# A change to a kernel

A Trainium2 kernel in Tile. Each change is traced through the code before it is run; then its result is given, and at the end why.

## The inputs

From the reference program:

~~~python
D_MODEL = 2048
BATCH = 1
SEQ = 512
DEPTH = 1
MIX_WIDTH = D_MODEL
MLA_WIDTH = D_MODEL // 2
HGRN_WIDTH = MIX_WIDTH - MLA_WIDTH
MLA_HEADS = 8
MLA_V_DIM = MLA_WIDTH // MLA_HEADS
MLA_NOPE_DIM = 128
MLA_ROPE_DIM = 64
MLA_Q_RANK = D_MODEL // 4
MLA_KV_RANK = D_MODEL // 8
ROPE_BASE = 10000.0
Q_BLOCK = 128
HGRN_HEADS = 8
HGRN_KEY_DIM = 128
HGRN_VAL_DIM = HGRN_WIDTH // HGRN_HEADS
HGRN_QK_WIDTH = HGRN_HEADS * HGRN_KEY_DIM
HGRN_CHUNK = 64
D_FF = 4 * D_MODEL
NORM_EPS = 1e-6
N_MOD = 6
IN_WIDTH = MLA_Q_RANK + MLA_KV_RANK + MLA_ROPE_DIM + 3 * HGRN_QK_WIDTH + 2 * HGRN_WIDTH
kernel_name = "hymba_mla_hgrn2_adaln_encoder_layer"
_drawn_inputs = setup_inputs
def setup_inputs(seed: int = 0) -> dict:
    key = jax.random.key(seed)
    ks = jax.random.split(key, 24)
    f32 = jnp.float32
    def nrm(k, shape, fan_in, s=1.0):
        return jax.random.normal(k, shape, f32) * (s * fan_in ** -0.5)
    def gain(k, shape):
        return 1.0 + 0.05 * jax.random.normal(k, shape, f32)
    offs = jax.random.randint(ks[2], (BATCH, 1), 0, 1024, dtype=jnp.int32)
    positions = (jnp.arange(SEQ, dtype=jnp.int32)[None, :] + offs).astype(jnp.int32)
    return {
        "x": jax.random.normal(ks[0], (BATCH, SEQ, D_MODEL), f32),
        "c": jax.random.normal(ks[1], (BATCH, D_MODEL), f32),
        "positions": positions,
        "w_mod": nrm(ks[3], (DEPTH, D_MODEL, N_MOD * D_MODEL), D_MODEL, 0.5),
        "b_mod": 0.01 * jax.random.normal(ks[4], (DEPTH, N_MOD * D_MODEL), f32),
        "pre_mix_g": gain(ks[5], (DEPTH, D_MODEL)),
        "post_mix_g": gain(ks[6], (DEPTH, D_MODEL)),
        "pre_mlp_g": gain(ks[7], (DEPTH, D_MODEL)),
        "post_mlp_g": gain(ks[8], (DEPTH, D_MODEL)),
        "w_in": nrm(ks[9], (DEPTH, D_MODEL, IN_WIDTH), D_MODEL),
        "q_norm_g": gain(ks[10], (DEPTH, MLA_Q_RANK)),
        "kv_norm_g": gain(ks[11], (DEPTH, MLA_KV_RANK)),
        "w_uq": nrm(ks[12], (DEPTH, MLA_Q_RANK, MLA_HEADS * (MLA_NOPE_DIM + MLA_ROPE_DIM)), MLA_Q_RANK),
        "w_ukv": nrm(ks[13], (DEPTH, MLA_KV_RANK, MLA_HEADS * (MLA_NOPE_DIM + MLA_V_DIM)), MLA_KV_RANK),
        "hgrn_norm_g": gain(ks[14], (DEPTH, HGRN_VAL_DIM)),
        "hgrn_lb_logits_fwd": 0.1 * jax.random.normal(ks[15], (DEPTH + 1, HGRN_QK_WIDTH), f32),
        "hgrn_lb_logits_bwd": 0.1 * jax.random.normal(ks[16], (DEPTH + 1, HGRN_QK_WIDTH), f32),
        "w_out": nrm(ks[17], (DEPTH, MIX_WIDTH, D_MODEL), MIX_WIDTH),
        "w_up": nrm(ks[18], (DEPTH, D_MODEL, D_FF), D_MODEL),
        "w_down": nrm(ks[19], (DEPTH, D_FF, D_MODEL), D_FF),
    }
def setup_inputs(seed=0):
    import zlib
    import numpy as np
    out = dict(_drawn_inputs(seed))
    spreads = {}
    factors = {'b_mod': 3.315,
     'post_mix_g': 3.703,
     'pre_mlp_g': 3.606,
     'post_mlp_g': 3.915,
     'q_norm_g': 8.0,
     'kv_norm_g': 8.0,
     'hgrn_norm_g': 17.537,
     'hgrn_lb_logits_fwd': 3.898,
     'hgrn_lb_logits_bwd': 4.306}
    for name, (base, spread) in spreads.items():
        noise = np.random.default_rng([zlib.crc32(name.encode()), seed]).standard_normal(out[name].shape)
        drawn = base * np.exp(spread * noise) if base else spread * noise
        out[name] = __import__('jax').numpy.asarray(drawn.astype(out[name].dtype))
    for name, factor in factors.items():
        out[name] = (out[name] * factor).astype(out[name].dtype)
    return out
~~~

## The kernel

This version passes the check below. Parts that the changes do not touch are left out, as marked.

~~~python
from contextlib import ExitStack
import numpy as np
import concourse.bass as bass
import concourse.tile as tile
from concourse import mybir
from concourse.masks import make_identity
from concourse._compat import with_exitstack
F32 = mybir.dt.float32
F32R = mybir.dt.float32r
I32 = mybir.dt.int32
U8 = mybir.dt.uint8
AF = mybir.ActivationFunctionType
ALU = mybir.AluOpType
AX = mybir.AxisListType
PSUM = bass.MemoryType.PSUM
DRAM = bass.MemoryType.DRAM
P = 128
S = 512
NT = S // P
D = 2048
KD = D // P
FF = 8192
HEADS = 8
EPS = 1e-6
O_Q, O_KV, O_HQ, O_FF, O_FB, O_HI, O_HG = 0, 512, 832, 1856, 2880, 3904, 4928
SM_SCALE = 192.0 ** -0.5
LEVELS = [1, 2, 4, 8, 16, 32, 64]
MAGIC = 12582912.0
PRI = 35
def _pieces(value, n):
    out, rest = [], np.float64(value)
    for _ in range(n):
        p = np.array([rest], np.float32)
        p.view(np.uint32)[:] &= np.uint32(0xFFFFF000)
        out.append(float(p[0]))
        rest = rest - np.float64(p[0])
    return out
@with_exitstack
def encoder_layer(ctx: ExitStack, tc: tile.TileContext, a, out):
    nc = tc.nc
    def pool(name, bufs=1, **kw):
        return tc.tile_pool(name=name, bufs=bufs, reuse_waits="tile", **kw)
    def ap(t, off, dims):
        return bass.AP(t.tensor, t.offset + off, [list(t.ap[0])] + [list(d) for d in dims])
    const = ctx.enter_context(pool("const"))
    stream = ctx.enter_context(pool("stream", 3))
    small = ctx.enter_context(pool("small", 2))
    banks = {}
    def psum(n_mm, n_sd):
        if banks:
            banks["ctx"].close()
        banks["ctx"] = ExitStack()
        banks["mm"] = banks["ctx"].enter_context(pool("mm", n_mm, space=PSUM))
        banks["sd"] = banks["ctx"].enter_context(pool("sd", n_sd, space=PSUM))
# ... lines 55 to 58 left out
    w_mod, w_in, w_uq, w_ukv = a["w_mod"][0], a["w_in"][0], a["w_uq"][0], a["w_ukv"][0]
    w_out, w_up, w_down = a["w_out"][0], a["w_up"][0], a["w_down"][0]
    x2_d = dram.tile([S, D], F32, name="x2_d")
    def mmt(name):
        return banks["mm"].tile([P, 512], F32, tag="mm", name=name)
    def sdt(name):
        return banks["sd"].tile([P, 512], F32, tag="sd", name=name)
    ident = const.tile([P, P], F32, name="ident")
    make_identity(nc, ident)
    ones = const.tile([P, P], F32, name="ones")
    nc.vector.memset(ones, 1.0)
    eps = const.tile([P, 1], F32, name="eps")
    nc.vector.memset(eps, EPS)
    cols = const.tile([P, 96], F32, name="cols")
    cols2 = const.tile([P, 38], F32, name="cols2")
    cond = const.tile([P, KD], F32, name="cond")
    lbA = const.tile([P, 16], F32, name="lbA")
    lbN = const.tile([P, 16], F32, name="lbN")
    lbB = const.tile([P, 16], F32, name="lbB")
    hgb = const.tile([P, P], F32, name="hgb")
    cosT = const.tile([P, NT, 64], F32, name="cosT")
    sinT = const.tile([P, NT, 64], F32, name="sinT")
    hs = const.tile([P, KD], F32, name="hs")
    hb = const.tile([P, KD], F32, name="hb")
    hs2 = const.tile([P, KD], F32, name="hs2")
    hb2 = const.tile([P, KD], F32, name="hb2")
    def rows(v, lo, hi):
        return v[0, lo * P:hi * P].rearrange("(r p) -> r p", p=P)
    with pool("setup") as sp:
        stc = sp.tile([P, KD], F32, name="stc")
        nc.scalar.dma_start(stc, a["c"][0].rearrange("(p k) -> p k", k=KD))
        th = sp.tile([P, KD], F32, name="cth")
# ... lines 91 to 96 left out
    def lower_bounds(sp):
        st2 = sp.tile([P, P], F32, name="st2")
# ... lines 99 to 105 left out
        lb = sp.tile([P, 16], F32, name="lb")
        mx = sp.tile([P, 16], F32, name="lmx")
        e0 = sp.tile([P, 16], F32, name="le0")
        e1 = sp.tile([P, 16], F32, name="le1")
# ... lines 110 to 124 left out
    def rope_tables(sp):
        posi = sp.tile([P, NT], I32, name="posi")
        nc.scalar.dma_start(posi, a["positions"][0].rearrange("(t p) -> p t", p=P), allow_slow_non_contiguous=True)
        ifq = sp.tile([P, 32], F32, name="ifq")
        nc.scalar.dma_start(ifq, a["inv_freq"][0:1, :].partition_broadcast(P)[:, 0, :])
        posf = sp.tile([P, NT], F32, name="posf")
        nc.vector.tensor_copy(posf, posi)
        ang = sp.tile([P, NT, 32], F32, name="ang")
        nh = sp.tile([P, NT, 32], F32, name="nh")
        nl = sp.tile([P, NT, 32], F32, name="nl")
# ... lines 135 to 147 left out
        s1 = sp.tile([P, NT, 32], F32, name="s1")
        nc.scalar.activation(s1, ang, AF.Sin)
        sh = sp.tile([P, NT, 32], F32, name="shalf")
# ... lines 151 to 156 left out
    def load(pieces, nk, w, own=None):
        raw = own() if own else stream.tile([P, 1024], F32, tag="raw", name="raw", bufs=4)
        v = raw[:, :nk * w].rearrange("p (k n) -> p k n", k=nk)
        off = 0
        for src, n in pieces:
            dst = v[:, :, off:off + n]
            if src.shape[1] != nk:
                dst = dst[:, 0].rearrange("p (g c) -> p g c", g=2)
            nc.sync.dma_start(dst, src)
            off += n
        return raw, v
    def split(raw, n):
        H = stream.tile([P, 1024], F32R, tag="wH", name="wH")
        nc.scalar.copy(H[:, :n], raw[:, :n])
        L = stream.tile([P, 1024], F32R, tag="wL", name="wL", bufs=2)
        nc.vector.tensor_tensor(L[:, :n], raw[:, :n], H[:, :n].bitcast(F32), ALU.subtract)
        return H, L
    def wslice(w, k0, nk, c0, n):
        return w[k0 * P:(k0 + nk) * P, c0:c0 + n].rearrange("(k p) n -> p k n", p=P)
    def chunk(pieces, nk, w):
        with tc.high_priority(offset=PRI):
            raw, _ = load(pieces, nk, w)
            H, L = split(raw, nk * w)
        return [t[:, :nk * w].rearrange("p (k n) -> p k n", k=nk) for t in (H, L)]
    def mm3(o, s_h, s_l, m_h, m_l, first, last):
        nc.tensor.matmul(o, s_h, m_h, start=first, stop=False)
        nc.tensor.matmul(o, s_h, m_l, start=False, stop=False)
        nc.tensor.matmul(o, s_l, m_h, start=False, stop=last)
    def hl(h_out, l_out, src):
        nc.scalar.copy(h_out, src)
        nc.vector.tensor_tensor(l_out, src, h_out.bitcast(F32), ALU.subtract)
    def rstd(r, ss, n):
        nc.scalar.activation(r, ss, AF.Sqrt, bias=eps[:, 0:1], scale=1.0 / n)
        nc.vector.reciprocal(r, r)
    def interleave(units, n):
        for _ in range(n):
            if units:
                units.pop(0)()
    def mod_block(accs, spans, fin, own=None, pri=PRI):
# ... lines 196 to 198 left out
        def source(k0, nk):
            rows_ = w_mod.rearrange("(p k) n -> p k n", k=KD)[:, k0:k0 + nk]
            if nk > 1 or len(spans) == 1:
                return [(rows_[:, :, col:col + n], n) for col, n in spans]
            (c0, n), (c1, _) = spans
            return [(rows_[:, 0, c0:c0 + 2 * (c1 - c0)].rearrange("p (g c) -> p g c", g=2)[:, :, 0:n], 2 * n)]
        def step(c):
            def run():
                with tc.high_priority(offset=pri):
                    _, v = load(source(nk * c, nk), nk, w, own)
                    for k in range(nk):
                        kt = nk * c + k
                        if kt == 0:
                            st["acc"] = accs.tile([P, 1024], F32, tag="modacc", name="modacc", bufs=2)
                            nc.vector.tensor_scalar(st["acc"][:, :w], v[:, k, :], cond[:, 0:1], None, ALU.mult)
                        else:
                            nc.vector.scalar_tensor_tensor(st["acc"][:, :w], v[:, k, :], cond[:, kt:kt + 1],
                                                           st["acc"][:, :w], ALU.mult, ALU.add)
            return run
        def end():
            with tc.high_priority(offset=pri):
                fin(st["acc"])
        return [step(c) for c in range(KD // nk)] + [end]
    def to_cols(h_b, h_s, b_b, b_s, g):
        def fin(acc):
            ps = sdt("modc")
            n = h_b.shape[-1]
            for j in range(2 * n):
                nc.tensor.matmul(ps[:, j:j + 1], acc[:, j * P:(j + 1) * P], ones[:, 0:1], start=True, stop=True)
            nc.vector.tensor_tensor(h_b, ps[:, 0:n], b_b, ALU.add)
            nc.vector.tensor_tensor(h_s, ps[:, n:2 * n], b_s, ALU.add)
            nc.vector.scalar_tensor_tensor(h_s, h_s, 1.0, g, ALU.add, ALU.mult)
        return fin
    def to_row(dst, col, gv, gcol):
        def fin(acc):
            for o in (0, 512):
                bb = gp.tile([P, 512], F32, tag="modb", name="modb", bufs=1)
                nc.sync.dma_start(bb, a["b_mod"][0:1, col + o:col + o + 512].partition_broadcast(P)[:, 0, :])
                gb = gp.tile([P, 512], F32, tag="modg", name="modg", bufs=1)
                nc.sync.dma_start(gb, gv[0:1, gcol + o:gcol + o + 512].partition_broadcast(P)[:, 0, :])
                ps = sdt("modr")
                nc.tensor.matmul(ps, ones, acc[:, o:o + 512], start=True, stop=True)
                d = dst[:, o:o + 512]
                nc.vector.tensor_tensor(d, ps, bb, ALU.add)
                nc.vector.tensor_tensor(d, d, gb, ALU.mult)
        return fin
    def blk(t, i):
        return t[:, 4 * i:4 * i + 4]
    with ExitStack() as ph:
        hp = ph.enter_context(pool("hp"))
        hH = hp.tile([P, KD, S], F32R, name="hH")
        hL = hp.tile([P, KD, S], F32R, name="hL")
        hg = ph.enter_context(pool("hg"))
        masks = hg.tile([P, len(LEVELS), P], U8, name="masks")
        gt_t = {}
        def q_tile():
            return hg.tile([P, S], F32, tag="q", name="q", bufs=2)
        def z_tile():
            return hg.tile([P, 2, S], F32, tag="z", name="z", bufs=2)
        def v_tile():
            return hg.tile([P, NT, 256], F32, tag="v", name="v", bufs=2)
        def pair_pieces(kind, p, k0, nk):
            o1, o2 = (O_HQ, O_FF) if kind == "qf" else (O_FB, O_HI)
            return [(wslice(w_in, k0, nk, o1 + 256 * p, 256), 256), (wslice(w_in, k0, nk, o2 + 256 * p, 256), 256)]
        def group_pieces(gid, k0, nk):
            kind, p = gid
            if kind == "hg":
                return [(wslice(w_in, k0, nk, O_HG + 512 * p, 512), 512)], 512
            if kind == "ql":
                return [(wslice(w_in, k0, nk, O_Q, 512), 512)], 512
            if kind == "kv":
                return [(wslice(w_in, k0, nk, O_KV, 320), 320)], 320
            return pair_pieces(kind, p, k0, nk), 512
        def bank_mms(gid, n, o, kt, H, L, k, first, last):
            kind = gid[0]
            if kind in ("hg", "ql", "kv"):
                w = 320 if kind == "kv" else 512
                ts_ = slice(n * P, (n + 1) * P)
                mm3(o[:, :w], hH[:, kt, ts_], hL[:, kt, ts_], H[:, k, :], L[:, k, :], first, last)
            elif kind == "qf" or n < 2:
                ns = slice(n * P, (n + 1) * P)
                mm3(o, H[:, k, ns], L[:, k, ns], hH[:, kt, :], hL[:, kt, :], first, last)
            else:
                for t in (2 * n - 4, 2 * n - 3):
                    ts_ = slice(t * P, (t + 1) * P)
                    ov = o[:, (t % 2) * 256:(t % 2) * 256 + 256]
                    mm3(ov, hH[:, kt, ts_], hL[:, kt, ts_], H[:, k, 256:512], L[:, k, 256:512],
                        first and t % 2 == 0, last and t % 2 == 1)
        def group_mms(gid, pss, kt, H, L, k, first, last):
            for n in range(4):
                bank_mms(gid, n, pss[n], kt, H, L, k, first, last)
        def run_block(gid, k0, k1, units, per, steps=(), rate=0.0):
            credit = 0.0
            pss = [mmt(f"g{gid[0]}{gid[1]}_{n}") for n in range(4)]
            for kt in range(k0, k1, 2):
                pcs, w = group_pieces(gid, kt, 2)
                H, L = chunk(pcs, 2, w)
                interleave(units, per)
                for n in range(4):
                    for k in range(2):
                        bank_mms(gid, n, pss[n], kt + k, H, L, k, kt + k == k0, kt + k == k1 - 1)
                    credit += rate / 4
                    if credit >= 1:
                        credit -= 1
                        advance(steps)
            return pss
        def start_block(gid, k0, k1, units, per, tiles):
            hl_ = []
            for kt in range(k0, k1, 2):
                pcs, w = group_pieces(gid, kt, 2)
                hl_.append(chunk(pcs, 2, w))
                interleave(units, per)
            for n, d in enumerate(acc_dst(gid, tiles)):
                ps = mmt(f"s{gid[0]}_{n}")
                for kt in range(k0, k1):
                    H, L = hl_[(kt - k0) // 2]
                    bank_mms(gid, n, ps, kt, H, L, kt % 2, kt == k0, kt == k1 - 1)
                with tc.high_priority(offset=PRI):
                    if k0 == 0:
                        nc.scalar.copy(d, ps)
                    else:
                        nc.vector.tensor_tensor(d, d, ps, ALU.add)
        def acc_dst(gid, tiles):
            kind = gid[0]
            if kind == "hg":
                return [tiles[gid][:, t, :] for t in range(NT)]
            if kind == "qf":
                q0, q1, z0, z1 = tiles[gid]
                return [q0, q1, z0[:, 0, :], z1[:, 0, :]]
            z0, z1, v = tiles[gid]
            return [z0[:, 1, :], z1[:, 1, :], v[:, 0:2, :].rearrange("p a b -> p (a b)"),
                    v[:, 2:4, :].rearrange("p a b -> p (a b)")]
        def evac_direct(gid, pss, tiles):
            d = acc_dst(gid, tiles)
            ctx_ = tc.high_priority(offset=PRI)
            ctx_.__enter__()
            for n in range(4):
                if gid[0] == "qf" and n >= 2 or gid[0] == "bi" and n < 2:
                    nc.scalar.activation(d[n], pss[n], AF.Tanh, scale=0.5)
                else:
                    nc.scalar.copy(d[n], pss[n])
            ctx_.__exit__(None, None, None)
        def hgrn_head(hd, q, z, v, j, gate, raw):
            w = wk
            if raw:
                nc.scalar.activation(z, z, AF.Tanh, scale=0.5)
            KR = w.tile([P, 2, S], F32, tag="KR", name="KR")
            QP = w.tile([P, 2, S], F32, tag="QP", name="QP")
# ... lines 347 to 350 left out
            M = w.tile([P, S], F32, tag="M", name="M", bufs=2)
            nc.vector.tensor_tensor(M, KR[:, 0, :], KR[:, 1, :], ALU.add)
            def merged(t, h):
                return ap(t, 0, [[2 * h, S // (2 * h)], [S + h, 2], [1, h]])
            def take(h):
                M = w.tile([P, S], F32, tag="M", name="M", bufs=2)
                nc.scalar.copy(M.rearrange("p (x b i) -> p x b i", b=2, i=h), merged(KR, h))
                return M
            yield
            A = w.tile([P, NT, S], F32, tag="A", name="A")
            Adiag = ap(A, 0, [[S + P, NT], [1, P]])
            ps = sdt("hd")
            for t in range(NT):
                ts_ = slice(t * P, (t + 1) * P)
                nc.tensor.matmul(ps[:, ts_], M[:, ts_], q[:, ts_], start=True, stop=True)
            nc.scalar.copy(Adiag, ps.rearrange("p (t s) -> p t s", t=NT))
            M = take(1)
# ... lines 368 to 371 left out
            for h in LEVELS + [128, 256]:
                if h < 128:
                    ps = sdt("hl")
                    for t in range(NT):
                        ts_ = slice(t * P, (t + 1) * P)
                        nc.tensor.matmul(ps[:, ts_], M[:, ts_],
                                         ap(QP, t * P, [[2 * h, P // (2 * h)], [S + h, 2], [1, h]]),
                                         start=True, stop=True)
                elif h == 128:
                    ps = sdt("h128")
                    for t in range(0, NT, 2):
                        for b in range(2):
                            src, dst = (t, t + 1) if b == 0 else (t + 1, t)
                            o = ps[:, (t + b) * P:(t + b + 1) * P]
                            nc.tensor.matmul(o, KR[:, b, src * P:(src + 1) * P], QP[:, 1 - b, dst * P:(dst + 1) * P],
                                             start=True, stop=True)
                else:
                    for b in range(2):
                        ps = sdt("h256")
# ... lines 391 to 396 left out
                if h < 256:
                    kv, qv = merged(KR, h), merged(QP, h)
                    if h == 1:
                        KRE.tensor_tensor(kv, kv, ap(z, 1, [[2, np_], [S - 1, 2], [0, 1]]), ALU.mult)
                    else:
                        KRE.tensor_tensor(kv, kv, ap(T, 1, [[2, np_], [nblk - 1, 2], [0, h]]), ALU.mult)
                    Mn = take(2 * h) if h < 64 else None
                    if h == 1:
                        for d in range(2):
                            qh = QP[:, 1 - d, 1 - d::2]
                            nc.vector.tensor_tensor(qh, qh, z[:, d, d::2], ALU.mult)
                    else:
                        nc.vector.tensor_tensor(qv, qv, ap(T, nblk + 1, [[2, np_], [nblk - 1, 2], [0, h]]), ALU.mult)
                if h < 128:
                    odd = LEVELS.index(h) % 2
                    T2 = w.tile([P, 3, np_], F32, tag=f"T{2 + odd}", name="T2")
                    if h == 64:
                        gv = gate[:, :, (hd % 4) * P:(hd % 4 + 1) * P]
                        sg = w.tile([P, S], F32, tag="M", name="sg", bufs=2).rearrange("p (t e) -> p t e", t=NT)
# ... lines 416 to 419 left out
                    if h == 1:
                        zv = z.rearrange("p d (x i) -> p d x i", i=2)
                        nc.gpsimd.tensor_tensor(T2[:, 0:2, :], zv[:, :, :, 0], zv[:, :, :, 1], ALU.mult)
                        nc.gpsimd.tensor_tensor(T2[:, 2, :], zv[:, 0, :, 0], zv[:, 0, :, 1], ALU.mult)
                    else:
                        nc.gpsimd.tensor_tensor(T2, ap(T, 0, [[nblk, 3], [2, np_]]), ap(T, 1, [[nblk, 3], [2, np_]]),
                                                ALU.mult)
                    T = T2
# ... lines 428 to 430 left out
                    M = Mn
# ... lines 432 to 440 left out
            r_t = w.tile([P, S], F32, tag="M", name="rt", bufs=2).rearrange("p (t e) -> p t e", t=NT)
            ss = small.tile([P, NT], F32, tag="ss", name="ss")
# ... lines 443 to 450 left out
            for t in range(NT):
                nc.tensor.transpose(ps[:, t * P:(t + 1) * P], r_t[:, t, :], ident)
            hl(recH[:, :, hd, :], recL[:, :, hd, :], ps.rearrange("p (t s) -> p t s", t=NT))
            yield
        def hgrn_pair(p, tiles, raw):
            q0, q1, z0, z1 = tiles[("qf", p)]
            v = tiles[("bi", p)][2]
            g = [hgrn_head(2 * p + j, q, z, v, j, gt_t[p // 2], raw) for j, (q, z) in enumerate(((q0, z0), (q1, z1)))]
            for _ in range(11):
                next(g[0])
                yield
            for a in g[0]:
                next(g[1])
                yield
            yield from g[1]
        def advance(steps):
            for _ in steps:
                return
        def pair_tiles(kind, p, tiles):
            if kind == "qf":
                tiles[("qf", p)] = [q_tile(), q_tile(), z_tile(), z_tile()]
            else:
                tiles[("bi", p)] = tiles[("qf", p)][2:] + [v_tile()]
        tiles = {}
        with pool("start", side="right") as stp:
            xn = stp.tile([P, NT, D], F32, name="xn")
            diag = stp.tile([P, NT, P], F32, name="diag")
            ss = small.tile([P, NT], F32, tag="ssl", name="ssx")
            def mraw():
                return stp.tile([P, 1024], F32, tag="mraw", name="mraw", bufs=4)
            bounds = [0, 2, 4, 8, 12, 16]
            mod = []
            for i in range(5):
                k0, k1 = bounds[i], bounds[i + 1]
                w = (k1 - k0) * P
                ks = slice(k0, k1)
                mod.append(mod_block(hg, [(P * k0, w), (2048 + P * k0, w)],
                                     to_cols(hb[:, ks], hs[:, ks], b_sa[:, ks], b_ca[:, ks], g_mix[:, ks]), mraw,
                                     PRI if i else 0))
            ahead = [u for m in mod[1:] for u in m]
            pers = [3, 4, 2, 2, 0]
            cuts = [0, 2, 4, 6, 8]
            for t in range(NT):
                nc.sync.dma_start(xn[:, t, :], x_d[t * P:(t + 1) * P, :])
                for u in mod[0][cuts[t]:cuts[t + 1]]:
                    u()
# ... lines 497 to 515 left out
            g0 = hg.tile([P, NT, 512], F32, tag="gate", name="gate", bufs=2)
# ... lines 517 to 520 left out
            g1 = hg.tile([P, NT, 512], F32, tag="gate", name="gate", bufs=2)
            gt_t[1] = g1
            order = [("hg", 0), ("qf", 0), ("bi", 0)]
            res = [banks["mm"].tile([P, 512], F32, tag="res", name=f"res{t}", bufs=4) for t in range(NT)]
            for i in range(5):
                k0, k1 = bounds[i], bounds[i + 1]
                with tc.high_priority(offset=PRI):
                    for kt in range(k0, k1):
                        ps = sdt("xT")
                        for t in range(NT):
                            pt, xs = ps[:, t * P:(t + 1) * P], xn[:, t, kt * P:(kt + 1) * P]
                            if i == 0:
                                nc.tensor.matmul(pt, xs, diag[:, t, :], start=True, stop=True)
                            else:
                                nc.tensor.transpose(pt, xs, ident)
                        hv = stp.tile([P, S], F32, tag="hv", name="hv", bufs=2)
# ... lines 537 to 542 left out
                for kt in range(k0, k1, 2):
                    pcs, w = group_pieces(("hg", 1), kt, 2)
                    H, L = chunk(pcs, 2, w)
# ... lines 546 to 550 left out
            mk = stream.tile([P, 1024], F32, tag="raw", name="mkraw", bufs=4)
            mv = mk[:, :len(LEVELS) * P].bitcast(I32).rearrange("p (l t) -> p l t", l=len(LEVELS))
            nc.sync.dma_start(mv, a["masks"].rearrange("l s t -> s l t"))
            nc.gpsimd.tensor_copy(masks, mv)
            for t in range(NT):
                nc.scalar.copy(g1[:, t, :], res[t])
        psum(5, 3)
        with pool("trig", side="right") as tp:
            lower_bounds(tp)
            rope_tables(tp)
        recp = ctx.enter_context(pool("recp", side="right"))
        recH = recp.tile([P, NT, 8, P], F32R, name="recH")
        recL = recp.tile([P, NT, 8, P], F32R, name="recL")
# ... lines 564 to 569 left out
        KRE = nc.vector
        RATE = {'qf': 1.75, 'bi': 1.25, 'kv': 1, 'ql': 2}
        PER = {'qf': 0, 'bi': 2, 'kv': 1}
        steps = hgrn_pair(0, tiles, True)
        for p in range(1, 4):
            for kind in ("qf", "bi"):
                gid = (kind, p)
                pss = run_block(gid, 0, KD, units, PER[kind], steps, RATE[kind])
                pair_tiles(kind, p, tiles)
                evac_direct(gid, pss, tiles)
            for _ in steps:
                pass
# ... lines 582 to 584 left out
        krr = small.tile([P, NT, 64], F32, tag="krr", name="krr", bufs=1)
        def to_features(dst, dH, dL, gain, kt):
            ps = sdt("latT")
            for t in range(NT):
                nc.tensor.transpose(ps[:, t * P:(t + 1) * P], dst[t][:, kt * P:(kt + 1) * P], ident)
            nc.scalar.activation(dH[:, kt, :], ps, AF.Copy, scale=gain[:, kt:kt + 1])
            nc.vector.scalar_tensor_tensor(dL[:, kt, :], ps, gain[:, kt:kt + 1], dH[:, kt, :].bitcast(F32),
                                           ALU.mult, ALU.subtract)
        def last_pair(pair):
            yield from pair
            wk_ctx.close()
            front = fr_ctx.enter_context(pool("front", side="right"))
            for n, k in (("kvH", 2), ("kvL", 2), ("qlH", 4), ("qlL", 4)):
                lat[n] = front.tile([P, k, S], F32R, name=n)
            for kt in range(2):
                to_features(lat["kv"], lat["kvH"], lat["kvL"], gkv, kt)
                yield
        steps = last_pair(steps)
        for gid, w, rate in ((("kv", 0), 256, RATE["kv"]), (("ql", 0), 512, RATE["ql"])):
            pss = run_block(gid, 0, KD, units, PER["kv"], steps, rate)
            if w == 256:
                t4 = v_tile()
                dst = [t4[:, t, :] for t in range(NT)]
            else:
                t2 = [z_tile(), z_tile()]
                dst = [t2[t // 2][:, t % 2, :] for t in range(NT)]
            lat[gid[0]] = dst
            ss = small.tile([P, NT], F32, tag="ssl", name="ssl")
            with tc.high_priority(offset=PRI):
                for t in range(NT):
                    nc.scalar.activation(dst[t], pss[t][:, :w], AF.Square, accum_out=ss[:, t:t + 1])
                    if w == 256:
                        nc.vector.tensor_copy(krr[:, t, :], pss[t][:, 256:320])
                rstd(ss, ss, w)
                for t in range(NT):
                    nc.vector.tensor_scalar(dst[t], pss[t][:, :w], ss[:, t:t + 1], None, ALU.mult)
        for _ in steps:
            pass
        kvH, kvL, qlH, qlL = (lat[n] for n in ("kvH", "kvL", "qlH", "qlL"))
        for kt in range(4):
            to_features(lat["ql"], qlH, qlL, gq, kt)
        interleave(units, len(units))
    attp = ctx.enter_context(pool("attp"))
    atH = attp.tile([P, NT, 8, P], F32R, name="atH")
    atL = attp.tile([P, NT, 8, P], F32R, name="atL")
    with ExitStack() as ph:
        rop = ph.enter_context(pool("rop"))
        QS = rop.tile([P, HEADS, S], F32R, name="QS")
        KS = rop.tile([P, S], F32R, name="KS")
        KX = rop.tile([P, S], F32R, name="KX")
        def rotate(dst, src, t, n, tmp):
            c = cosT[:, t, :][:, None, :].broadcast_to([P, n, 64])
            nc.vector.tensor_tensor(dst, src, c, ALU.mult)
            for o in (0, 32):
                s_ = sinT[:, t, o:o + 32][:, None, :].broadcast_to([P, n, 32])
                nc.vector.tensor_tensor(tmp[:, :, o:o + 32], src[:, :, 32 - o:64 - o], s_, ALU.mult)
            nc.vector.tensor_tensor(dst, dst, tmp, ALU.add)
        hd_p = ph.enter_context(pool("heads", 2))
        wts, qk, vv, pt_t, pe_t = {}, {}, {}, {}, {}
        def kv_weights(pp):
            wts["kv", pp] = [t.rearrange("p k (h b c) -> p k h b c", h=2, b=2)
                             for t in chunk([(wslice(w_ukv, 0, 2, 512 * pp, 512), 512)], 2, 512)]
        def q_weights(pp):
            with tc.high_priority(offset=PRI):
                raw = stream.tile([P, 1024], F32, tag="raw", name="raw", bufs=4)
                rv = raw.rearrange("p (k h c) -> p k h c", k=4, h=2)
                src = w_uq.rearrange("(k p) (h c) -> p k h c", p=P, c=192)
                for j in range(2):
                    nc.sync.dma_start(rv[:, :, j, :], src[:, :, 2 * pp + j, 0:P])
                wts["q", pp] = [t.rearrange("p (k h c) -> p k h c", k=4, h=2) for t in split(raw, 1024)]
        def project_q(hd):
            pp, j = hd // 2, hd % 2
            if j == 0:
                q_weights(pp)
            qwH, qwL = wts["q", pp]
            ps = mmt("qnp")
            for kt in range(4):
                mm3(ps, qwH[:, kt, j, :], qwL[:, kt, j, :], qlH[:, kt, :], qlL[:, kt, :], kt == 0, kt == 3)
            qH = hd_p.tile([P, S], F32R, tag="qH", name="qH")
            qL = hd_p.tile([P, S], F32R, tag="qL", name="qL")
            hl(qH, qL, ps)
            qk["q", hd] = (qH, qL)
        def project_kv(hd):
            pp, j = hd // 2, hd % 2
            if j == 0:
                kv_weights(pp)
            kvwH, kvwL = wts["kv", pp]
            ps = mmt("knp")
            for kt in range(2):
                mm3(ps, kvwH[:, kt, j, 0, :], kvwL[:, kt, j, 0, :], kvH[:, kt, :], kvL[:, kt, :], kt == 0, kt == 1)
            kH = hd_p.tile([P, S], F32R, tag="kH", name="kH")
            kL = hd_p.tile([P, S], F32R, tag="kL", name="kL")
            hl(kH, kL, ps)
            qk["k", hd] = (kH, kL)
            if j == 0:
                vH = hd_p.tile([P, NT, 256], F32R, tag="vH", name="vH")
                vL = hd_p.tile([P, NT, 256], F32R, tag="vL", name="vL")
                for t2 in range(2):
                    ps = mmt("vp")
                    for t in (2 * t2, 2 * t2 + 1):
                        ts_ = slice(t * P, (t + 1) * P)
                        o = ps[:, (t % 2) * 256:(t % 2) * 256 + 256]
                        for kt in range(2):
                            mm3(o, kvH[:, kt, ts_], kvL[:, kt, ts_], kvwH[:, kt, :, 1, :], kvwL[:, kt, :, 1, :],
                                kt == 0, kt == 1)
                    hl(vH[:, 2 * t2:2 * t2 + 2, :], vL[:, 2 * t2:2 * t2 + 2, :],
                       ps.rearrange("p (a b) -> p a b", a=2))
                vv[pp] = (vH, vL)
        project_kv(0)
        rqb = hd_p.tile([P, 2, HEADS, 2, 64], F32, tag="pH", name="rqb", bufs=1)
        rqt = hd_p.tile([P, 2, HEADS, 64], F32, tag="pL", name="rqt", bufs=1)
        ps = sdt("krT")
        for t in range(NT):
            rkb = hd_p.tile([P, S], F32, tag="pe", name="rkb")
            rk = rkb[:, 0:P].rearrange("p (a b) -> p a b", a=2)
            tmp = rkb[:, P:P + 64].rearrange("p (a b) -> p a b", a=1)
            rotate(rk[:, 0:1, :], krr[:, t:t + 1, :], t, 1, tmp)
            nc.vector.tensor_copy(rk[:, 1, :], rk[:, 0, :])
            nc.tensor.transpose(ps[:, t * P:(t + 1) * P], rk.rearrange("p a b -> p (a b)"), ident)
        hl(KS, KX, ps)
        pss = [mmt(f"qr{t}") for t in range(NT)]
        for k0 in range(0, 4, 2):
            src = w_uq[k0 * P:(k0 + 2) * P, :].rearrange("(k p) (h c) -> p k h c", p=P, c=192)
            with tc.high_priority(offset=PRI):
                raw = stream.tile([P, 1024], F32, tag="raw", name="raw", bufs=4)
                rv = raw.rearrange("p (k h c) -> p k h c", k=2, h=HEADS)
                for k in range(2):
                    nc.sync.dma_start(rv[:, k], src[:, k, :, 128:192])
                H, L = split(raw, 1024)
            for k in range(2):
                kt = k0 + k
                for t in range(NT):
                    ts_ = slice(t * P, (t + 1) * P)
                    mm3(pss[t], qlH[:, kt, ts_], qlL[:, kt, ts_], H[:, k * 512:(k + 1) * 512],
                        L[:, k * 512:(k + 1) * 512], kt == 0, kt == 3)
        for t in range(NT):
            rq = rqb[:, t % 2]
            tmp = rqt[:, t % 2]
            rotate(rq[:, :, 0, :], pss[t].rearrange("p (h c) -> p h c", h=HEADS), t, HEADS, tmp)
            nc.scalar.copy(rq[:, :, 1, :], rq[:, :, 0, :])
            for g in range(2):
                ps = sdt("qrT")
                for h in range(4):
                    nc.tensor.transpose(ps[:, h * P:(h + 1) * P],
                                        rq[:, 4 * g + h].rearrange("p a b -> p (a b)"), ident)
                pv = ps.rearrange("p (h s) -> p h s", h=4)
                dst = QS[:, 4 * g:4 * g + 4, t * P:(t + 1) * P]
                nc.scalar.copy(dst, pv)
                nc.vector.tensor_tensor(dst[64:128], pv[64:128], dst[64:128].bitcast(F32), ALU.subtract)
        def scores(hd, t):
            (qH, qL), (kH, kL) = qk["q", hd], qk["k", hd]
            ts_ = slice(t * P, (t + 1) * P)
            ps = sdt("sc")
            mm3(ps, qH[:, ts_], qL[:, ts_], kH, kL, True, False)
            nc.tensor.matmul(ps, QS[:, hd, ts_], KS, start=False, stop=False)
            nc.tensor.matmul(ps, QS[0:64, hd, ts_], KX[0:64, :], start=False, stop=True)
            st = small.tile([P, 4], F32, tag="sm", name="sm", bufs=4)
            nc.vector.reduce_max(st[:, 0:1], ps, axis=AX.X)
            nc.vector.tensor_scalar(st[:, 1:2], st[:, 0:1], -SM_SCALE, None, ALU.mult)
            pe = hd_p.tile([P, S], F32, tag="pe", name="pe")
            nc.scalar.activation(pe, ps, AF.Exp, bias=st[:, 1:2], scale=SM_SCALE, accum_out=st[:, 2:3])
            nc.vector.reciprocal(st[:, 3:4], st[:, 2:3])
            nc.vector.tensor_scalar(pe, pe, st[:, 3:4], None, ALU.mult)
            pe_t[hd, t] = pe
        def flip(hd, t):
            if t == 0:
                pt_t[hd] = (hd_p.tile([P, NT, S], F32R, tag="pH", name="pH", bufs=1),
                            hd_p.tile([P, NT, S], F32R, tag="pL", name="pL", bufs=1))
            pH, pL = pt_t[hd]
            pe = pe_t.pop((hd, t))
            pt = mmt("pT")
            for k in range(NT):
                nc.tensor.transpose(pt[:, k * P:(k + 1) * P], pe[:, k * P:(k + 1) * P], ident)
            ts_ = slice(t * P, (t + 1) * P)
            hl(pH[:, :, ts_], pL[:, :, ts_], pt.rearrange("p (k s) -> p k s", k=NT))
        def weigh(hd):
            pp, j = hd // 2, hd % 2
            vH, vL = vv[pp]
            pH, pL = pt_t.pop(hd)
            ps = mmt("av")
            for k in range(NT):
                mm3(ps, vH[:, k, j * P:(j + 1) * P], vL[:, k, j * P:(j + 1) * P], pH[:, k, :], pL[:, k, :],
                    k == 0, k == NT - 1)
            hl(atH[:, :, hd, :], atL[:, :, hd, :], ps.rearrange("p (t s) -> p t s", t=NT))
        project_q(0)
        for hd in range(HEADS + 1):
            if hd < HEADS:
                scores(hd, 0)
            if hd:
                flip(hd - 1, 2)
            if hd < HEADS:
                scores(hd, 1)
            if hd:
                flip(hd - 1, 3)
            if hd < HEADS:
                scores(hd, 2)
            if hd:
                weigh(hd - 1)
            if hd < HEADS:
                flip(hd, 0)
                scores(hd, 3)
                if hd + 1 < HEADS:
                    project_q(hd + 1)
                    project_kv(hd + 1)
                flip(hd, 1)
    fr_ctx.close()
    def cat(kt):
        return (atH, atL, kt) if kt < 8 else (recH, recL, kt - 8)
    gp = ctx.enter_context(pool("gp"))
    G = gp.tile([P, D], F32, name="G")
    with ExitStack() as ph:
        wo = ph.enter_context(pool("wo"))
        GA = wo.tile([P, D], F32, name="GA")
        mix = wo.tile([P, NT, D], F32, name="mix")
        ssm = small.tile([P, NT, 4], F32, tag="ssm", name="ssm", bufs=1)
        units = []
        for i in range(2):
            c = 2 * 2048 + 1024 * i
            units += mod_block(gp, [(c, 1024)], to_row(GA[:, 1024 * i:1024 * i + 1024], c, a["post_mix_g"], 1024 * i))
        kts = list(range(8, 16)) + list(range(8))
        def project_out(c, toks, per):
            pss = {t: mmt(f"wo{t}") for t in toks}
            for i in range(0, KD, 2):
                H, L = chunk([(wslice(w_out, kts[i], 2, 512 * c, 512), 512)], 2, 512)
                interleave(units, per)
                for t in toks:
                    for k in range(2):
                        cH, cL, kk = cat(kts[i] + k)
                        mm3(pss[t], cH[:, t, kk, :], cL[:, t, kk, :], H[:, k, :], L[:, k, :],
                            i + k == 0, i + k == KD - 1)
            cs = slice(512 * c, 512 * c + 512)
            for t in toks:
                jk = wo.tile([P, S], F32, tag="jk", name="jk", bufs=1)
                nc.scalar.activation(jk, pss[t], AF.Square, accum_out=ssm[:, t, c:c + 1])
                nc.vector.tensor_tensor(mix[:, t, cs], pss[t], GA[:, cs], ALU.mult)
        def residual(t):
            xr = wo.tile([P, D], F32, tag="xr", name="xr", bufs=2)
            nc.sync.dma_start(xr, x_d[t * P:(t + 1) * P, :])
            m = mix[:, t, :]
            r = small.tile([P, 2], F32, tag="r2", name="r2")
            nc.vector.reduce_sum(r[:, 0:1], ssm[:, t, :], axis=AX.X)
            rstd(r[:, 0:1], r[:, 0:1], D)
            nc.vector.scalar_tensor_tensor(m, m, r[:, 0:1], xr, ALU.mult, ALU.add)
            nc.sync.dma_start(x2_d[t * P:(t + 1) * P, :], m)
            nc.scalar.activation(xr, m, AF.Square, accum_out=r[:, 1:2])
            rstd(r[:, 1:2], r[:, 1:2], D)
            nc.vector.tensor_scalar(xr, m, r[:, 1:2], None, ALU.mult)
            for g in range(4):
# ... lines 833 to 835 left out
                hv = wo.tile([P, S], F32, tag="hv2", name="hv2", bufs=2)
                for k in range(4):
                    kt = 4 * g + k
                    ks = slice(k * P, (k + 1) * P)
                    if k % 2:
                        nc.scalar.activation(hv[:, ks], ps[:, ks], AF.Identity, scale=hs2[:, kt:kt + 1],
                                             bias=hb2[:, kt:kt + 1])
                    else:
                        nc.vector.tensor_scalar(hv[:, ks], ps[:, ks], hs2[:, kt:kt + 1], hb2[:, kt:kt + 1],
                                                ALU.mult, ALU.add)
                cH, cL, kk = cat(4 * g)
                hl(cH[:, t, kk:kk + 4, :], cL[:, t, kk:kk + 4, :], hv.rearrange("p (k s) -> p k s", k=4))
        for c in range(3):
            project_out(c, range(NT), 3)
# ... lines 850 to 853 left out
    with ExitStack() as ph:
        ml = ph.enter_context(pool("ml"))
        y = ml.tile([P, NT, D], F32, name="y")
# ... lines 857 to 860 left out
        NG = FF // 512
        def up(g, halves=((0, 4),)):
            pss = [mmt(f"up{n}") for n in range(4)]
            for t0, t1 in halves:
                for k0 in range(0, KD, 2):
                    H, L = chunk([(wslice(w_up, k0, 2, 512 * g, 512), 512)], 2, 512)
                    interleave(units, 1 if g > 1 else 0)
                    for n in range(4):
                        ns = slice(n * P, (n + 1) * P)
                        o = pss[n][:, t0 * P:t1 * P]
                        for k in range(2):
                            cH, cL, kk = cat(k0 + k)
                            mm3(o, H[:, k, ns], L[:, k, ns], cH[:, t0:t1, kk, :], cL[:, t0:t1, kk, :],
                                k0 + k == 0, k0 + k == KD - 1)
            uH = ml.tile([P, 4, S], F32R, tag="uH", name="uH", bufs=2)
            uL = ml.tile([P, 4, S], F32R, tag="uL", name="uL", bufs=2)
            for n in range(4):
                r = ml.tile([P, S], F32, tag="relu", name="relu", bufs=2)
                nc.scalar.activation(r, pss[n], AF.Relu)
                nc.vector.tensor_tensor(r, r, r, ALU.mult)
                hl(uH[:, n, :], uL[:, n, :], r)
            return uH, uL
        def down(g, u):
            uH, uL = u
            for c in range(4):
                pss = [mmt(f"dn{t}") for t in range(NT)]
                for k0 in range(0, 4, 2):
                    H, L = chunk([(wslice(w_down, 4 * g + k0, 2, 512 * c, 512), 512)], 2, 512)
                    for t in range(NT):
                        ts_ = slice(t * P, (t + 1) * P)
                        for k in range(2):
                            mm3(pss[t], uH[:, k0 + k, ts_], uL[:, k0 + k, ts_], H[:, k, :], L[:, k, :],
                                k0 + k == 0, k0 + k == 3)
                for t in range(NT):
                    yv = y[:, t, 512 * c:512 * c + 512]
                    if g == 0:
                        nc.scalar.copy(yv, pss[t])
                    else:
                        nc.vector.tensor_tensor(yv, yv, pss[t], ALU.add)
        def down_last(g, u):
            uH, uL = u
            held = []
            for i in range(8):
                c, k0 = i // 2, 2 * (i % 2)
                with tc.high_priority(offset=PRI):
                    raw, _ = load([(wslice(w_down, 4 * g + k0, 2, 512 * c, 512), 512)], 2, 512)
                    dH, dL = (atH, atL) if i < 4 else (recH, recL)
                    o = (i % 4) * 1024
                    H = ap(dH, o, [[1, 1024]])
                    L = ap(dL, o, [[1, 1024]])
                    hl(H, L, raw)
                held.append((ap(dH, o, [[512, 2], [1, 512]]), ap(dL, o, [[512, 2], [1, 512]])))
            for t in range(NT):
                ts_ = slice(t * P, (t + 1) * P)
                xr = ml.tile([P, D], F32, tag="x2r", name="x2r")
                nc.sync.dma_start(xr, x2_d[t * P:(t + 1) * P, :])
                r = small.tile([P, 6], F32, tag="r6", name="r6")
                for c in range(4):
                    cs = slice(512 * c, 512 * c + 512)
                    ps = mmt(f"dl{t}")
                    for k in range(4):
                        H, L = held[2 * c + k // 2]
                        mm3(ps, uH[:, k, ts_], uL[:, k, ts_], H[:, k % 2, :], L[:, k % 2, :], k == 0, k == 3)
                    yv = y[:, t, cs]
                    nc.vector.tensor_tensor(yv, yv, ps, ALU.add)
                    jk = ml.tile([P, S], F32, tag="relu", name="yjk", bufs=2)
# ... lines 927 to 930 left out
                for c in range(4):
                    cs = slice(512 * c, 512 * c + 512)
                    nc.vector.scalar_tensor_tensor(y[:, t, cs], y[:, t, cs], r[:, 0:1], xr[:, cs], ALU.mult, ALU.add)
                    nc.sync.dma_start(out[t * P:(t + 1) * P, cs], y[:, t, cs])
        prev = up(0, ((0, 2), (2, 4)))
        for g in range(1, NG):
# ... lines 937 to 940 left out
_INS = ["x", "c", "positions", "w_mod", "b_mod", "pre_mix_g", "post_mix_g", "pre_mlp_g", "post_mlp_g", "w_in",
        "q_norm_g", "kv_norm_g", "w_uq", "w_ukv", "hgrn_norm_g", "hgrn_lb_logits_fwd", "hgrn_lb_logits_bwd",
        "w_out", "w_up", "w_down"]
def _constants():
    s = np.arange(P)[:, None]
    t = np.arange(P)[None, :]
    masks = np.stack([((s // h) ^ 1) == (t // h) for h in LEVELS]).astype(np.int32)
    inv_freq = (10000.0 ** (-np.arange(32) / 32.0)).astype(np.float32)
    return {"masks": masks, "inv_freq": inv_freq[None, :]}
def build(nc, shapes):
    aps = {n: nc.dram_tensor(f"in_{n}_dram", s, mybir.dt.from_np(np.dtype(d)), kind="ExternalInput").ap()
           for n, (s, d) in shapes.items()}
    out = nc.dram_tensor("out_0_dram", (1, S, D), F32, kind="ExternalOutput").ap()
    with tile.TileContext(nc) as tc:
        encoder_layer(tc, aps, out[0])
def kernel(**inputs):
    import concourse.bacc as bacc
    from concourse.bass_utils import run_bass_kernel_spmd
    arrays = {n: np.ascontiguousarray(inputs[n]) for n in _INS}
    arrays.update(_constants())
    nc = bacc.Bacc("TRN2", target_bir_lowering=False, num_devices=1)
    build(nc, {n: (v.shape, v.dtype) for n, v in arrays.items()})
    r = run_bass_kernel_spmd(nc, [{f"in_{n}_dram": v for n, v in arrays.items()}], core_ids=[0])
    return r.results[0]["out_0_dram"]
~~~

## The check

Each version is built for the chip and then run in the instruction-level simulator with its race detector on. The run must end, and the outputs must be finite and agree with the reference within bounds. A version can fail by a data race, a semaphore race, a deadlock, NaN or inf, wrong values, a read of memory that it has not written, or a refusal by the build. The simulator fills memory that was never written with NaN and refuses most reads of bytes that still belong to an earlier tile. Tile gives a tile its slot at its first write; tiles of one tag take their slots in the order in which the code first writes them, while other ready work may be reordered; a deadlock over slots is found when the kernel is built. The race detector takes semaphore waits and drains, with what follows from them, as order. Queue order serves between TensorE's matmuls and transposes, except in the row-tile case below; on another engine it does not order a compute instruction's write after an earlier compute instruction's read, whatever the distance. It also counts as data races, when nothing orders them, two engines on one PSUM bank and 32-partition quadrant, reads included; two matmuls from different row tiles of one tiling mode into one bank and quadrant; and two Pool instructions in which different Q7 cores both read or both write the same 16 partitions, the cores being counted from each operand's start partition. A wait on an engine's compute instruction covers its earlier compute instructions. Most reads of SBUF or PSUM bytes last written under another tensor's name are refused, padding included.

## Change 1, to the kernel above

~~~diff
--- before.py
+++ after.py
@@ -690,7 +690,26 @@
                     hl(vH[:, 2 * t2:2 * t2 + 2, :], vL[:, 2 * t2:2 * t2 + 2, :],
                        ps.rearrange("p (a b) -> p a b", a=2))
                 vv[pp] = (vH, vL)
+        qrw = []
+        for k0 in range(0, 4, 2):
+            src = w_uq[k0 * P:(k0 + 2) * P, :].rearrange("(k p) (h c) -> p k h c", p=P, c=192)
+            with tc.high_priority(offset=PRI):
+                raw = stream.tile([P, 1024], F32, tag="raw", name="raw", bufs=4)
+                rv = raw.rearrange("p (k h c) -> p k h c", k=2, h=HEADS)
+                for k in range(2):
+                    nc.sync.dma_start(rv[:, k], src[:, k, :, 128:192])
+                if k0 == 0:
+                    H, L = (hd_p.tile([P, NT, 256], F32R, tag=g, name="qrw") for g in ("vH", "vL"))
+                    hl(H, L, raw.rearrange("p (t c) -> p t c", t=NT))
+                    for k in range(2):
+                        qrw.append([w.rearrange("p t c -> p (t c)")[:, k * S:(k + 1) * S] for w in (H, L)])
+                else:
+                    for k, g in enumerate(("q", "k")):
+                        H, L = (hd_p.tile([P, S], F32R, tag=g + x, name="qrw") for x in "HL")
+                        hl(H, L, raw[:, k * S:(k + 1) * S])
+                        qrw.append([H, L])
         project_kv(0)
+        project_q(0)
         rqb = hd_p.tile([P, 2, HEADS, 2, 64], F32, tag="pH", name="rqb", bufs=1)
         rqt = hd_p.tile([P, 2, HEADS, 64], F32, tag="pL", name="rqt", bufs=1)
         ps = sdt("krT")
@@ -702,25 +721,14 @@
             nc.vector.tensor_copy(rk[:, 1, :], rk[:, 0, :])
             nc.tensor.transpose(ps[:, t * P:(t + 1) * P], rk.rearrange("p a b -> p (a b)"), ident)
         hl(KS, KX, ps)
-        pss = [mmt(f"qr{t}") for t in range(NT)]
-        for k0 in range(0, 4, 2):
-            src = w_uq[k0 * P:(k0 + 2) * P, :].rearrange("(k p) (h c) -> p k h c", p=P, c=192)
-            with tc.high_priority(offset=PRI):
-                raw = stream.tile([P, 1024], F32, tag="raw", name="raw", bufs=4)
-                rv = raw.rearrange("p (k h c) -> p k h c", k=2, h=HEADS)
-                for k in range(2):
-                    nc.sync.dma_start(rv[:, k], src[:, k, :, 128:192])
-                H, L = split(raw, 1024)
-            for k in range(2):
-                kt = k0 + k
-                for t in range(NT):
-                    ts_ = slice(t * P, (t + 1) * P)
-                    mm3(pss[t], qlH[:, kt, ts_], qlL[:, kt, ts_], H[:, k * 512:(k + 1) * 512],
-                        L[:, k * 512:(k + 1) * 512], kt == 0, kt == 3)
         for t in range(NT):
+            pq = mmt(f"qr{t}")
+            ts_ = slice(t * P, (t + 1) * P)
+            for kt in range(4):
+                mm3(pq, qlH[:, kt, ts_], qlL[:, kt, ts_], *qrw[kt], kt == 0, kt == 3)
             rq = rqb[:, t % 2]
             tmp = rqt[:, t % 2]
-            rotate(rq[:, :, 0, :], pss[t].rearrange("p (h c) -> p h c", h=HEADS), t, HEADS, tmp)
+            rotate(rq[:, :, 0, :], pq.rearrange("p (h c) -> p h c", h=HEADS), t, HEADS, tmp)
             nc.scalar.copy(rq[:, :, 1, :], rq[:, :, 0, :])
             for g in range(2):
                 ps = sdt("qrT")
@@ -766,7 +774,6 @@
                 mm3(ps, vH[:, k, j * P:(j + 1) * P], vL[:, k, j * P:(j + 1) * P], pH[:, k, :], pL[:, k, :],
                     k == 0, k == NT - 1)
             hl(atH[:, :, hd, :], atL[:, :, hd, :], ps.rearrange("p (t s) -> p t s", t=NT))
-        project_q(0)
         for hd in range(HEADS + 1):
             if hd < HEADS:
                 scores(hd, 0)
~~~

### Trace

1. The diff, hunk by hunk.
 - Hunk 1 adds `qrw = []` and a loop over `k0` = 0, 2. It loads rope columns of `w_uq` into `stream` tag "raw" and splits them into `hd_p` tiles of tags vH, vL (k0 = 0) and qH, qL, kH, kL (k0 = 2). `project_q(0)` is added right after `project_kv(0)`.
 - Hunk 2 removes the four `qr` banks held together, their weight loop and two uses of wH/wL. It makes one "mm" tile `pq` per t, with twelve matmuls.
 - Hunk 3 removes the old `project_q(0)` before the head loop.

2. Python of the new block. `hd_p`, `hl`, `stream` and `w_uq` exist by then, and `project_q` and `q_weights` are defined above. Each generator `(hd_p.tile(...) for x in "HL")` is unpacked at once, so `g` has its current value. `mm3(pq, ..., *qrw[kt], kt == 0, kt == 3)` expands to seven positional arguments matching `o, s_h, s_l, m_h, m_l, first, last`. The loop name `g` is rebound later by `for g in range(2)`, and no printed nested function reads it free.

3. Are the values in the right order? `raw` is 1024 wide, viewed "p (k h c)" with k=2, h=8, c=64, so row block k fills columns 512k to 512k+511. For k0 = 0, `hl(H, L, raw.rearrange("p (t c) -> p t c", t=NT))` writes [P, 4, 256] tiles in the same flat order, and `"p t c -> p (t c)"` then `[:, k * S:(k + 1) * S]` gives 0:512 for kt 0 and 512:1024 for kt 1. For k0 = 2, `raw[:, k * S:(k + 1) * S]` gives kt 2 to the q tags and kt 3 to the k tags. The list is therefore kt 0, 1, 2, 3, each entry [H, L], the same operands as the removed `H[:, k * 512:(k + 1) * 512]`.

4. Shapes and dtypes against the tags. vH and vL tiles are [P, NT, 256] F32R, 4096 bytes per partition, exactly what `project_kv` makes. qH, qL, kH, kL are [P, S] F32R, 2048 bytes, as before. No tag grows, and pH/pL are untouched, so no space is added. The engines are those of `hl`: a ScalarE copy from SBUF to F32R and a VectorE subtract from SBUF. Both SBUF inputs of the subtract start at partition 0, so the Trainium skill's hazard for inputs in different quadrants does not arise.

5. Every byte read has a writer under its own name: for k0 = 0 the DMAs fill all of raw (two of 8 x 64), and `hl` writes all 1024 columns of H and L. For k0 = 2 each 512-wide tile is wholly written. Matmuls at kt = 0 to 3 read only those.

6. Slots of the two-deep tags, in code order.
 - kH/kL: qrw kt 3 takes the first slot, `project_kv(0)` the second, `project_kv(1)` needs the first again.
 - qH/qL: qrw kt 2, then `project_q(0)`, then `project_q(1)`.
 - vH/vL: qrw kt 0/1, then vv[0] from `project_kv(0)`, then vv[1] at `project_kv(2)`.
 
 Could the third of any wait for something behind itself? The qrw tiles are last read by the `qr3` matmuls (t = 3, kt up to 3), which come before the whole head loop in code. `project_q(1)` and `project_kv(1)` are at hd = 0 after `scores(0, 3)`; for these slots they wait on `qr3` only, and `qr3` does not need head 1. The middle trip hd = 1: `project_q(2)` wants the slot of head 0's q, freed by `scores(0, 3)`, and `project_kv(2)` wants the vH slot of the qrw tiles, already free. At hd = 3, `project_kv(4)` wants vv[0]'s slot, freed by `weigh(1)` at hd = 2. The last request, `project_kv(7)` at hd = 6, is the kH slot of head 5, done at hd = 5. No cycle.

7. What would have happened without moving `project_q(0)`? It is irrelevant to slot count: either place makes its tile the second of qH. Its inputs are `qlH`, `qlL` and wts["q", 0], all available: `to_features(lat["ql"], ...)` ran before this phase.

8. The stream tags. "raw" has four slots, with first-write order qrw 0, qrw 1, kv weights, q weights. Each raw is released after its two split instructions. wL has two slots: `kv_weights(0)` takes one and is held to `project_kv(1)`; `q_weights(0)` takes the other and is held to `project_q(1)`. Does anything want a third wL in between? The removed `split(raw, 1024)` calls were the only ones there, and qrw no longer uses wL. The next request is `q_weights(1)` inside `project_q(2)` at hd = 1, after both holders finished at hd = 0. That closes, and wH with three slots is looser.

9. Does a qrw raw wait on `hd_p` memory in a circle? The H/L writes under `tc.high_priority(offset=PRI)` may first need bytes of closed earlier pools. Users of those bytes precede this code, and their raw tiles precede the qrw raws in the tag's write order. Thus no earlier reader can be waiting behind these raws.

10. PSUM. The "mm" order is knp, vp, vp, qnp, qr0 to qr3, then pT. The old code held four `qr` banks through eight weight slices; now each `pq` is filled by twelve consecutive matmuls, read by `rotate`, and freed. The printed `psum(5, 3)` allows this; lines 582 to 584 are left out and may set it again, but the demand has only dropped. Each pq has `start` at kt 0's first product and `stop` at kt 3's last, and a bank of its own, 512 fp32 wide. By the Trainium skill's PSUM page, a `first_mm` clears bits over its bank, and no other group is open in that bank. The TensorE writes and the VectorE `rotate` reads of one pq are a dependency on one tile, so no bank is shared by two engines unordered.

11. Is `rqb` still safe with t now interleaved? `rq = rqb[:, t % 2]` at t = 2 overwrites the half of t = 0, after its ScalarE copy and eight transposes. These are accesses to one tile, recorded as write-after-read, and the lines of that part are unchanged except for the source of `rotate`. `rqb` and `rqt` hold the single pH/pL slots until `flip(0, 0)`; the last transposes of t = 3 do not depend on it.

12. The pe tag: rkb four times, then `scores`. `scores(0, 2)` needs the slot of pe(0, 0), freed by `flip(0, 0)` later in code. Does the diff put a new obstacle before that flip? It needs a "mm" bank, whose predecessors are now qr0 to qr3; these are freed by `rotate`, which needs no pe slot. It also needs pH/pL from `rqb`/`rqt`, freed by the t = 3 transposes and `rotate`; the sd tiles of those transposes come before every "sc". So the flip can go ahead of `scores(0, 2)`.

13. Weighing. Values and coverage agree with the removed code, and shapes, slots and banks fit. The riskiest new access is `project_q(1)`/`project_kv(1)` overwriting the slots where qrw kt 2 and 3 lived; it is closed by `mm3(pq, ..., *qrw[kt], ...)` at t = 3 being their last reader, recorded on those tiles and ahead of the head loop. The partly unseen functions are not touched. The forecast is a pass.

Verdict before the run: it passes the check (chance of passing: 90 in 100).

### Result

The version passed the check.

## Why change 1 passed

A near version deadlocked:

~~~text
DeadlockException: Deadlock detected!
Tile wH_5930 (needed by I-5931, InstTensorCopy from kernel.py::170) is waiting for a slot of tag 'wH' (without tag= or offset=, a tile's tag is its name) of pool 'stream' (bufs=3); all of that tag's slots are held by wH_5816, wH_5899, wH_5923.
Tile wL_5925 (needed by I-5926, InstTensorTensor from kernel.py::172) is waiting for a slot of tag 'wL' (without tag= or offset=, a tile's tag is its name) of pool 'stream' (bufs=2); all of that tag's slots are held by wL_5818, wL_5901.
[cut]
~~~

From that version to this one:

~~~diff
--- before.py
+++ after.py
@@ -691,5 +691,24 @@
                        ps.rearrange("p (a b) -> p a b", a=2))
                 vv[pp] = (vH, vL)
+        qrw = []
+        for k0 in range(0, 4, 2):
+            src = w_uq[k0 * P:(k0 + 2) * P, :].rearrange("(k p) (h c) -> p k h c", p=P, c=192)
+            with tc.high_priority(offset=PRI):
+                raw = stream.tile([P, 1024], F32, tag="raw", name="raw", bufs=4)
+                rv = raw.rearrange("p (k h c) -> p k h c", k=2, h=HEADS)
+                for k in range(2):
+                    nc.sync.dma_start(rv[:, k], src[:, k, :, 128:192])
+                if k0 == 0:
+                    H, L = (hd_p.tile([P, NT, 256], F32R, tag=g, name="qrw") for g in ("vH", "vL"))
+                    hl(H, L, raw.rearrange("p (t c) -> p t c", t=NT))
+                    for k in range(2):
+                        qrw.append([w.rearrange("p t c -> p (t c)")[:, k * S:(k + 1) * S] for w in (H, L)])
+                else:
+                    for k, g in enumerate(("q", "k")):
+                        H, L = (hd_p.tile([P, S], F32R, tag=g + x, name="qrw") for x in "HL")
+                        hl(H, L, raw[:, k * S:(k + 1) * S])
+                        qrw.append([H, L])
         project_kv(0)
+        project_q(0)
         rqb = hd_p.tile([P, 2, HEADS, 2, 64], F32, tag="pH", name="rqb", bufs=1)
         rqt = hd_p.tile([P, 2, HEADS, 64], F32, tag="pL", name="rqt", bufs=1)
@@ -703,21 +722,9 @@
             nc.tensor.transpose(ps[:, t * P:(t + 1) * P], rk.rearrange("p a b -> p (a b)"), ident)
         hl(KS, KX, ps)
-        project_q(0)
-        qrw = []
-        for k0 in range(0, 4, 2):
-            src = w_uq[k0 * P:(k0 + 2) * P, :].rearrange("(k p) (h c) -> p k h c", p=P, c=192)
-            with tc.high_priority(offset=PRI):
-                raw = stream.tile([P, 1024], F32, tag="raw", name="raw", bufs=4)
-                rv = raw.rearrange("p (k h c) -> p k h c", k=2, h=HEADS)
-                for k in range(2):
-                    nc.sync.dma_start(rv[:, k], src[:, k, :, 128:192])
-                qrw.append(split(raw, 1024))
         for t in range(NT):
             pq = mmt(f"qr{t}")
             ts_ = slice(t * P, (t + 1) * P)
             for kt in range(4):
-                H, L = qrw[kt // 2]
-                ks = slice((kt % 2) * 512, (kt % 2) * 512 + 512)
-                mm3(pq, qlH[:, kt, ts_], qlL[:, kt, ts_], H[:, ks], L[:, ks], kt == 0, kt == 3)
+                mm3(pq, qlH[:, kt, ts_], qlL[:, kt, ts_], *qrw[kt], kt == 0, kt == 3)
             rq = rqb[:, t % 2]
             tmp = rqt[:, t % 2]
~~~

The place that could break is the two-slot "wL" tag of `stream` (with "wH" at three). `kv_weights(0)` fills one wL slot in `project_kv(0)`, and it is still read by `project_kv(1)`. `q_weights(0)` fills the other, and it is still read by `project_q(1)`. Both readers stand at hd = 0, after the qr loop.

The near version then ran `qrw.append(split(raw, 1024))` twice between them. Each call wants one more wL, and its products are read by every t of the qr loop. In code order the slots free only at `project_q(1)` and `project_kv(1)`, which come later; their inputs do not depend on the rope part, but their "mm" banks come after those of the qr loop and of `flip(0, 0)`, which needs the rope part through `QS`. The message fits: wL_5925 waits while wL_5818 and wL_5901 hold both slots, and wH_5930 waits behind wH_5816, wH_5899 and wH_5923. Likely the first two holders of each tag are the kv and q weights, and wH_5923 is the first qrw split; the message does not name their makers.

The passing version keeps these tiles out of wH/wL: `tag=g` with "vH", "vL", and `tag=g + x` place them in `hd_p` slots whose next claimant comes after their last read. The rule, slots handed out in first-write order, comes from the check's statement; the message gives the slot counts and the holders.

On a chip. No chip run of this version is shown, and a pass in the simulator leaves that open.

The trace in hindsight. The forecast was right. Step 8 decided it: wL has two slots, held across the rope part by the kv and q weights, and "qrw no longer uses wL". Step 6 closed the other half: third claimants of vH, qH and kH come after `qr3`. Step 10's "eight weight slices" holds only with H and L counted apart: the removed loop has two k0 trips of two k, so four slices of 512 columns in each. The conclusion on banks stands. Step 8 is false where it says "Each raw is released after its two split instructions": the raw of k0 = 2 is read by two `hl` calls, so by four instructions. It is still released without waiting for the qr loop. The result settles the open doubts on pool memory reuse in step 9, on the bank count behind the left-out lines in step 10, and on the pe order in step 12, for the checker only.

To carry over. When a change keeps split weights alive across code in which other tiles of the same tag are still held for later readers, count that tag's slots in first-write order. If the tiles move to another tag, check that the next claimant of each slot comes after their last read.
